# A change to a kernel

A Trainium2 kernel in Tile. Each change is traced through the code before it is run; then its result is given, and at the end why.

## The inputs

From the reference program:

~~~python
D_MODEL = 1024
BATCH = 1
SEQ = 512
DEPTH = 2
N_MIXERS = 2
N_S5_LAYERS = (DEPTH + 1) // 2
N_ATTN_LAYERS = DEPTH // 2
S5_GROUP = 16
S5_GROUPS = D_MODEL // S5_GROUP
S5_STATE = 64
S5_DT_MIN = 1e-3
S5_DT_MAX = 1e-1
S5_EIG_CLIP = -1e-4
ATTN_HEAD_DIM = 64
ATTN_HEADS = D_MODEL // (2 * ATTN_HEAD_DIM)
Q_BLOCK = 128
REL_BUCKETS = 32
REL_MAX_DIST = 128
D_FF = 2816
CONV_WIDTH = 3
NORM_EPS = 1e-6
SUBLN_EPS = 1e-5
kernel_name = "hybrid_s5_diffattn_convffn_encoder"
_drawn_inputs = setup_inputs
def setup_inputs(seed: int = 0) -> dict:
    key = jax.random.key(seed)
    ks = jax.random.split(key, 32)
    nA, nB = N_S5_LAYERS, N_ATTN_LAYERS
    G, P, C = S5_GROUPS, S5_STATE, S5_GROUP
    D, F, dh = D_MODEL, D_FF, ATTN_HEAD_DIM
    nrm = jax.random.normal
    f32 = jnp.float32
    lam_im_base = jnp.pi * jnp.arange(P, dtype=f32)
    return {
        "x": nrm(ks[0], (BATCH, SEQ, D), f32),
        "rel_bias": 0.5 * nrm(ks[1], (REL_BUCKETS, ATTN_HEADS), f32),
        "norm_mix_g": 1.0 + 0.02 * nrm(ks[2], (DEPTH, D), f32),
        "norm_ffn_g": 1.0 + 0.02 * nrm(ks[3], (DEPTH, D), f32),
        "final_norm_g": 1.0 + 0.02 * nrm(ks[4], (D,), f32),
        "s5_lambda_re": -0.5 + 0.01 * nrm(ks[5], (nA, 2, G, P), f32),
        "s5_lambda_im": lam_im_base + 0.01 * nrm(ks[6], (nA, 2, G, P), f32),
        "s5_log_step": jax.random.uniform(ks[7], (nA, 2, G), f32,
                                          minval=math.log(S5_DT_MIN), maxval=math.log(S5_DT_MAX)),
        "s5_b_re": nrm(ks[8], (nA, 2, G, P, C), f32) * (0.5 / C) ** 0.5,
        "s5_b_im": nrm(ks[9], (nA, 2, G, P, C), f32) * (0.5 / C) ** 0.5,
        "s5_c_re": nrm(ks[10], (nA, 2, G, C, P), f32) * (0.5 / P) ** 0.5,
        "s5_c_im": nrm(ks[11], (nA, 2, G, C, P), f32) * (0.5 / P) ** 0.5,
        "s5_d": nrm(ks[12], (nA, D), f32),
        "s5_glu_w": nrm(ks[13], (nA, D, D), f32) * D ** -0.5,
        "s5_glu_b": 0.01 * nrm(ks[14], (nA, D), f32),
        "attn_w_qkv": nrm(ks[15], (nB, D, 3 * D), f32) * D ** -0.5,
        "attn_lambda_q1": 0.1 * nrm(ks[16], (nB, dh), f32),
        "attn_lambda_k1": 0.1 * nrm(ks[17], (nB, dh), f32),
        "attn_lambda_q2": 0.1 * nrm(ks[18], (nB, dh), f32),
        "attn_lambda_k2": 0.1 * nrm(ks[19], (nB, dh), f32),
        "attn_subln_g": 1.0 + 0.02 * nrm(ks[20], (nB, 2 * dh), f32),
        "attn_w_o": nrm(ks[21], (nB, D, D), f32) * D ** -0.5,
        "ffn_w_up": nrm(ks[22], (DEPTH, D, 2 * F), f32) * D ** -0.5,
        "ffn_conv_w": nrm(ks[23], (DEPTH, CONV_WIDTH, 2 * F), f32) * CONV_WIDTH ** -0.5,
        "ffn_conv_b": 0.01 * nrm(ks[24], (DEPTH, 2 * F), f32),
        "ffn_w_down": nrm(ks[25], (DEPTH, F, D), f32) * F ** -0.5,
    }
def setup_inputs(seed=0):
    import zlib
    import numpy as np
    out = dict(_drawn_inputs(seed))
    spreads = {}
    factors = {'norm_ffn_g': 2.976,
     'final_norm_g': 24.284,
     's5_lambda_re': 200.0,
     's5_glu_b': 8.0,
     'attn_subln_g': 84.306,
     'ffn_conv_b': 4.931,
     's5_lambda_im': 24.32,
     's5_log_step': 25.515,
     's5_b_re': 33.728,
     's5_b_im': 33.56,
     's5_c_re': 33.704,
     's5_c_im': 33.4}
    for name, (base, spread) in spreads.items():
        noise = np.random.default_rng([zlib.crc32(name.encode()), seed]).standard_normal(out[name].shape)
        drawn = base * np.exp(spread * noise) if base else spread * noise
        out[name] = __import__('jax').numpy.asarray(drawn.astype(out[name].dtype))
    for name, factor in factors.items():
        out[name] = (out[name] * factor).astype(out[name].dtype)
    return out
~~~

## The kernel

This version passes the check below. Parts that the changes do not touch are left out, as marked.

~~~python
import math
from contextlib import ExitStack
import numpy as np
import concourse.bass as bass
import concourse.tile as tile
from concourse import mybir
from concourse._compat import with_exitstack
F32 = mybir.dt.float32
F32R = mybir.dt.float32r
I32 = mybir.dt.int32
AF = mybir.ActivationFunctionType
ALU = mybir.AluOpType
# ... lines 13 to 28 left out
NVEC = 393
@with_exitstack
def trunk(ctx, tc, xs, xt, sp, bx, cx, sv, vec, lamv, biasw, wglu, wup, wdn, wv, wqk, wo, out):
    nc = tc.nc
    V, S, G, PE, SY = nc.vector, nc.scalar, nc.gpsimd, nc.tensor, nc.sync
    def pool(name, bufs, side=None, space=None):
        kw = dict(name=name, bufs=bufs, reuse_waits="tile")
        if side:
            kw["side"] = side
        if space:
            kw["space"] = space
        return tc.alloc_tile_pool(**kw)
    ctx.enter_context(tc.manual_schedule())
    const = pool("const", 1, "left")
    hup = pool("hup", 1, "left")
    ap_ = pool("arena", 4, "left")
    def arena(dt, shape, name):
        return ap_.tile(shape, dt, tag="A", name=name)
    u = hup.tile([128, 64, 64], F32, tag="hu", name="u")
    s5c = pool("s5c", 1, "left")
# ... lines 49 to 52 left out
    vect = const.tile([128, NVEC], F32, name="vect")
    izp = pool("iz", 1, "left")
    IZ = izp.tile([128, 64, 2, 2, 32], F32, name="IZ")
    syp = pool("syp", 4, "left")
    cpool = pool("cpool", 1, "right")
# ... lines 58 to 60 left out
    vs = pool("vs", 1, "right")
    sq = arena(F32, [128, 4096], "sq")
    tsc = arena(F32, [128, 4096], "tsc")
    bxt = arena(F32, [128, 2, 2048], "bxt")
# ... lines 65 to 71 left out
    SY.dma_start(out=vect, in_=vec)
# ... lines 73 to 79 left out
    S.activation(warm, ones, AF.Sin)
    units = [(wglu[i], 2048) for i in range(4)]
    def ffn_units(l):
        us = [(wup[l, j], 2048) for j in range(12)]
        us += [(wdn[l, m], 1408) for m in range(8)]
        us += [(wup[l, j], 2048) for j in range(12, 22)]
        us += [(wdn[l, 8 + m], 1408) for m in range(8)]
        return us
    units += ffn_units(0)
    units += [(wv[i], 1024) for i in range(8)]
# ... lines 90 to 95 stand in the diff
        def dma(self):
            i = self.nd
            if i < len(units):
                src, n = units[i]
                r = self.rawp.tile([128, 2048], F32, tag="raw", name=f"raw{i}")
# ... lines 101 to 130 stand in the diff
        for _ in range(iters):
            V.tensor_tensor(tmp, dst, dst, op=ALU.mult)
            if V is G:
                V.tensor_tensor(tmp, tmp, src, op=ALU.mult)
                V.tensor_scalar(tmp, tmp, -0.5, 1.5, op0=ALU.mult, op1=ALU.add)
                V.tensor_tensor(dst, dst, tmp, op=ALU.mult)
                continue
            V.scalar_tensor_tensor(tmp, tmp, -0.5, src, op0=ALU.mult, op1=ALU.mult)
            V.scalar_tensor_tensor(dst, tmp, 1.5, dst, op0=ALU.add, op1=ALU.mult)
    def chains(*gens):
        live = list(gens)
        while live:
            for g in list(live):
                try:
                    next(g)
# ... lines 146 to 157 left out
    def squares(i0, i1):
        for i in range(i0, i1):
            S.activation(sq[:, 1024 * i:1024 * i + 1024], uf[:, 1024 * i:1024 * i + 1024], AF.Square)
        for i in range(2 * i0, 2 * i1):
            PE.matmul(ssp, lhsT=bd, rhs=sq[:, 512 * i:512 * i + 512], start=(i == 0), stop=(i == 7))
    squares(0, 2)
    def gain(g0, g1):
        for gi in range(g0, g1):
            S.activation(u[:, gi], u[:, gi], AF.Copy, scale=gnu[:, gi:gi + 1])
    def ugain(c):
        ug = u[:, 8 * c:8 * c + 8]
        G.tensor_tensor(ug, ug, gnu[:, 8 * c:8 * c + 8].unsqueeze(2).to_broadcast([128, 8, 64]), op=ALU.mult)
    NGA = 40
    lre, lim, lst = spt[:, 0], spt[:, 1], spt[:, 2]
    def vexp(dst, z):
# ... lines 173 to 175 left out
        V.tensor_scalar(n, z, LOG2E, MAGIC, op0=ALU.mult, op1=ALU.add)
        yield
        V.tensor_scalar(n, n, MAGIC, None, op0=ALU.subtract)
# ... lines 179 to 183 left out
        V.tensor_scalar(p, r, EXP_C[7], None, op0=ALU.mult)
# ... lines 185 to 188 left out
        V.tensor_scalar(r.bitcast(I32), n, 127.0, 8388608.0, op0=ALU.add, op1=ALU.mult)
        yield
        V.scalar_tensor_tensor(dst, p, 1.0, r, op0=ALU.add, op1=ALU.mult)
        yield
    step, mag, ang, nn, rr, sh, cs, sn, zz = (tmp() for _ in range(9))
    nr, den, q1, q2, q3, q4 = (tmp() for _ in range(6))
# ... lines 195 to 197 left out
        V.tensor_tensor(q1, lre, lre, op=ALU.mult)
        yield
        V.tensor_tensor(q2, lim, lim, op=ALU.mult)
        yield
        V.tensor_tensor(den, q1, q2, op=ALU.add)
# ... lines 203 to 205 left out
    def ch_ang():
        V.tensor_tensor(ang, step, lim, op=ALU.mult)
# ... lines 208 to 210 left out
        V.tensor_scalar(nn, nn, MAGIC, None, op0=ALU.subtract)
# ... lines 212 to 219 left out
        S.activation(sh, rr, AF.Sin, scale=0.5)
# ... lines 221 to 225 left out
        V.tensor_tensor(cs, sh, sh, op=ALU.mult)
        yield
        V.tensor_scalar(cs, cs, -2.0, 1.0, op0=ALU.mult, op1=ALU.add)
        yield
    def ch_mag():
        V.tensor_tensor(zz, step, lre, op=ALU.mult)
# ... lines 232 to 241 left out
    V.tensor_tensor(PRh[:, 1], mag, cs, op=ALU.mult)
# ... lines 243 to 245 left out
    def cmul(orr, oi, ar, ai, br, bi, n, alt=0, V=V):
        v = [m[:, 0:64 * n] for m in (gbuf if V is G else mbuf[4 * alt:4 * alt + 4])]
        if n > 1:
            v = [m.rearrange("p (k d) -> p k d", d=64) for m in v]
        V.tensor_tensor(v[0], ar, br, op=ALU.mult)
        yield
        V.tensor_tensor(v[1], ai, bi, op=ALU.mult)
        yield
        V.tensor_tensor(v[2], ar, bi, op=ALU.mult)
        yield
        V.tensor_tensor(v[3], ai, br, op=ALU.mult)
        yield
        V.tensor_tensor(orr, v[0], v[1], op=ALU.subtract)
        yield
        V.tensor_tensor(oi, v[2], v[3], op=ALU.add)
# ... lines 261 to 270 left out
        V.tensor_tensor(q1, nr, lre, op=ALU.mult)
# ... lines 272 to 274 left out
        V.tensor_tensor(q2, nr, lim, op=ALU.mult)
        yield
        V.tensor_tensor(q1, q1, q3, op=ALU.add)
        yield
        V.tensor_tensor(q4, q4, q2, op=ALU.subtract)
# ... lines 280 to 297 left out
        for _ in range(3):
# ... lines 299 to 308 left out
    def ftab(g4):
        f = F[g4] = ps1.tile([128, 2, 2, 8, 16], F32, tag="F", name="F", bufs=2)
        for dr in range(2):
            for ti, tab in enumerate((FRh, FIh)):
                src = tab[64 * dr:64 * dr + 64, :, g4 * 16:g4 * 16 + 16]
                if dr == 0:
                    src = src[:, ::-1]
                for ri in range(2):
                    dst = f[64 * ri:64 * ri + 64, dr, ti]
# ... lines 318 to 325 left out
        G.tensor_tensor(ub, ub, rst.unsqueeze(1).to_broadcast([128, 8, 64]), op=ALU.mult)
# ... lines 327 to 346 left out
    W = []
    def wbuild():
        for c in range(16):
            b4, hf, dr = c // 4, c // 2 % 2, c % 2
# ... lines 351 to 353 left out
            dst = W[b4][:, dr, hf * 8:hf * 8 + 8]
# ... lines 355 to 364 left out
            else:
                for i in range(2):
                    wa = ps2.tile([128, 4, 8, 16], F32, tag="yp", name="wa", bufs=6)
                    part = slice(4 * i, 4 * i + 4)
# ... lines 369 to 424 left out
    def vmul2(b, vb):
# ... lines 426 to 433 left out
        else:
            kfix(6)
            for q in range(2):
                part = slice(4 * q, 4 * q + 4)
                V.tensor_tensor(vb2[:, part], bc(Yb, dr * 64 + p2 * 8)[:, part], tab[:, part], op=ALU.mult)
                V.tensor_tensor(vb[:, part], vb[:, part], vb2[:, part], op=ALU.add)
    def kfix(p2):
        kq, kp = kqs[p2], kpst.pop(p2)
# ... lines 442 to 446 left out
    acc = [s5c.tile([128, 2, 32], F32, name=f"acc{i}") for i in range(2)]
# ... lines 448 to 468 left out
    for b in range(16):
# ... lines 470 to 475 left out
        for q in range(2):
            if b < 16:
                last = b == 15 and q == 1
# ... lines 479 to 487 left out
        if b == 15:
# ... lines 489 to 492 left out
            in_mm(15, vtt.pop(15))
        if b < 16:
# ... lines 495 to 497 left out
            for q in range(2):
                for i in range(4):
                    dg = d0 + q * 4 + i
                    PE.matmul(
# ... lines 502 to 514 left out
            for _ in range(4):
                next(fgen, None)
            for _ in range((0, 4, 4, 2, 2, 2, 0, 0, 2, 2, 2, 2, 2, 2)[b] if b < 14 else 0):
                next(tgen, None)
        if dr == 1 and p2 > 0:
            kt(p2 - 1, kqs.pop(p2 - 1))
        for _ in range(WOPS.get(b, 0)):
            next(wgen)
    def toeplitz():
        kfix(7)
        kt(7, kqs.pop(7))
        vs.release()
        ps1.release()
        tp = pool("tp", 1, "left")
# ... lines 529 to 533 left out
        return tp, TT, pool("ps2", 1, space=PSUM), pool("w2p", 1, "right")
    yb = {}
    def intra(bk):
        yp = ps2.tile([128, 4, 8, 16], F32, tag="yp", name="yp", bufs=6)
        yb[bk] = yp
        for pl in range(4):
            for e in range(2):
                gi = (bk * 4 + pl) * 2 + e
                PE.matmul(yp[64 * e:64 * e + 64, pl], lhsT=u[:, gi], rhs=TT[:, :, gi], start=(pl == 0), stop=False,
                          skip_group_check=True)
# ... lines 544 to 546 left out
    def out_half(bk, half, dr):
        yp = yb[bk]
        j0 = 32 * half
        for pl in range(4):
            pr = bk * 4 + pl
            for e in range(2):
                gl = (pr % 8) * 2 + e
                r0 = 64 * e + j0
                PE.matmul(yp[r0:r0 + 32, pl], lhsT=IZ[:, j0:j0 + 32, dr, e, pr], rhs=W[pr // 8][:, dr, gl],
                          start=False, stop=True, skip_group_check=True, tile_position=(0, r0))
    S.activation(warm, ones, AF.Gelu_apprx_tanh)
    LS = 4
    def states(St, b8, dr, lo, hi, eng):
        for e in range(2):
            for ri in range(2):
                src = St[64 * e:64 * e + 64, lo:hi, dr, ri]
                if dr == 0:
                    dst = IZ[64 * ri:64 * ri + 64, b8 + lo:b8 + hi, dr, e]
                else:
                    dst = IZ[64 * ri:64 * ri + 64, 64 - b8 - hi:64 - b8 - lo, dr, e]
                    src = src[:, ::-1]
                (V.tensor_copy if eng is V else S.copy)(dst, src)
    def wchunk():
        for _ in range(3):
            next(wgen)
    plan = {}
    for at_s, kind, bk in EV:
        f = {"w": wchunk, "i": lambda bk=bk: intra(bk), "y": lambda bk=bk: S.copy(ys[:, bk], yb.pop(bk)), "f": lambda bk=bk: out_half(bk, 0, 0),
             "b": lambda bk=bk: out_half(bk, 1, 1)}[kind]
        plan.setdefault(at_s, []).append(f)
    for s in range(64):
# ... lines 578 to 584 left out
        cur = St[:, sl]
        if s < 63:
# ... lines 587 to 592 left out
            def prod(dr, st):
                V.tensor_tensor(prd[dr], st[:, dr].unsqueeze(1).to_broadcast([128, 2, 2, 32]), cft[dr], op=ALU.mult)
            def plus(dr, s):
                V.tensor_tensor(acc[dr], prd[dr][:, 0], IZ[:, s if dr == 0 else 63 - s, dr], op=ALU.add)
            def upd(dr):
                V.tensor_tensor(nx[:, dr], prd[dr][:, 1, ::-1], acc[dr], op=ALU.add)
            if s == 0:
                for f in (lambda: prod(0, cur), lambda: prod(1, cur), lambda: plus(0, 0), lambda: upd(0),
                          lambda: prod(0, nx), lambda: plus(0, 1), lambda: plus(1, 0), lambda: upd(1)):
# ... lines 602 to 604 left out
            for dr in dirs:
                prod(dr, cur)
            for dr in dirs:
                plus(dr, s)
            for dr in range(2):
                upd(dr)
        if s == 59:
            for dr in range(2):
                states(St, 56, dr, 0, LS, S)
        if sl == 7:
            for dr in range(2):
                states(St, s - 7, dr, LS if s == 63 else 0, 8, V if s == 63 and dr == 1 else S)
            St = Sn
    tp.release()
# ... lines 619 to 625 stand in the diff
    def ghl(m):
        i = (m % 4) * 2 + m // 4
        t = gx[i // 4]
        return t[:, i % 4, 0], t[:, i % 4, 1]
    Yt = {}
    def out_fin(bk):
        if bk in ASIDE:
            yb[bk] = psc.tile([128, 4, 8, 16], F32, tag="st"[bk], name="yf", bufs=1)
        yp = yb[bk]
        for pl in range(4):
            pr = bk * 4 + pl
            for dr in range(2):
                for e in range(2):
                    j0 = 32 * (1 - dr)
                    r0 = 64 * e + j0
                    PE.matmul(yp[r0:r0 + 32, pl], lhsT=IZ[:, j0:j0 + 32, dr, e, pr],
                              rhs=W[pr // 8][:, dr, (pr % 8) * 2 + e], start=bk in ASIDE and pl == 0, stop=True,
                              skip_group_check=True, tile_position=(0, r0))
        if bk % 2 == 0:
            Yt[bk // 2] = syp.tile([128, 8, 8, 16], F32, tag="yy", name="Y")
        y = yb.pop(bk)
# ... lines 647 to 651 left out
    def chan(blk):
        Y = Yt.pop(blk)
        if gx[blk // 2] is None:
            gx[blk // 2] = arena(F32R, [128, 4, 2, 512], f"gx{blk}")
        g = gx[blk // 2][:, 2 * (blk % 2):2 * (blk % 2) + 2].rearrange("p e i (j t) -> p i e j t", t=8)
        for hf in range(2):
            tr = ps2.tile([128, 2, 64, 4], F32, tag="yp", name="tr", bufs=6)
            for t in range(4):
                PE.transpose(tr[:, :, :, t].rearrange("p e j -> p (e j)"),
                             Y[:, 4 * hf + t].rearrange("p r c -> p (r c)"), ident)
            for e in range(2):
                ghi, glo = (g[:, i, e, :, 4 * hf:4 * hf + 4] for i in range(2))
                (S.copy if hf == 0 else V.tensor_copy)(ghi, tr[:, e])
                V.tensor_tensor(glo, tr[:, e], ghi.bitcast(F32), op=ALU.subtract)
    ws.split(0, eng=G)
    ws.split(1, eng=G)
# ... lines 668 to 671 left out
        if i > 0:
            chan(border[i - 1])
    chan(border[3])
    h = hup.tile([128, 8, 512], F32, tag="hu", name="h")
    for i in range(2):
        SY.dma_start(out=h[:, 4 * i:4 * i + 4], in_=xt[:, 2048 * i:2048 * i + 2048].rearrange("p (m t) -> p m t", t=512))
    ps2.release()
    psc.release()
    syp.release()
    izp.release()
    s5c.release()
    xnp = pool("xnp", 1, "left")
    wk = pool("wk", 1, "left")
    xhi = xnp.tile([128, 8, 512], F32R, name="xhi")
    xlo = xnp.tile([128, 8, 512], F32R, name="xlo")
    psd = [None]
    def mm3(ps, wh, wl, xh, xl, first, last):
        PE.matmul(ps, lhsT=wh, rhs=xh, start=first, stop=False)
        PE.matmul(ps, lhsT=wh, rhs=xl, start=False, stop=False)
        PE.matmul(ps, lhsT=wl, rhs=xh, start=False, stop=last)
    ssum = [None]
    pend = []
    def settle():
        for f in pend:
            f()
        pend.clear()
    def norm_part(m, gcol, first, split=True):
        settle()
        if split:
            gc = vect[:, gcol + m:gcol + m + 1]
            S.activation(xhi[:, m], h[:, m], AF.Copy, scale=gc)
            pend.append(lambda: V.scalar_tensor_tensor(
                xlo[:, m], h[:, m], gc, xhi[:, m].bitcast(F32), op0=ALU.mult, op1=ALU.subtract))
        sqt = wk.tile([128, 512], F32, tag="sqt", name="sqt", bufs=2)
        S.activation(sqt, h[:, m], AF.Square)
        if first:
            ssum[0] = wk.tile([128, 512], F32, tag="ssum", name="ssum", bufs=1)
            G.tensor_copy(ssum[0], sqt)
        else:
            G.tensor_tensor(ssum[0], ssum[0], sqt, op=ALU.add)
    def rstd_stat(src, n, eps, V=V):
        st = psd[0].tile([128, 512], F32, tag="aux", name="st", bufs=1)
        for q in range(4):
            PE.matmul(st[:, q:q + 1], lhsT=src[:, 128 * q:128 * q + 128], rhs=ones, start=True, stop=True)
        t3 = wk.tile([128, 3, 4], F32, tag="t3", name="t3", bufs=2)
        if V is G:
            S.activation(t3[:, 0], st[:, 0:4], AF.Copy, bias=eps, scale=1.0 / n)
# ... lines 719 to 722 left out
    def rstd_bcast(rt, n):
        rp = psd[0].tile([128, 512], F32, tag="aux", name="rp", bufs=1)
        for q in range(4):
            PE.matmul(rp[:, 128 * q:128 * q + 128], lhsT=rt[:, q:q + 1].to_broadcast([128, 128]), rhs=ident,
# ... lines 727 to 730 left out
    psd[0] = pool("ps3", 1, space=PSUM)
    gl = pool("glu", 1, "left")
    lamt = gl.tile([128, 4, 64], F32, name="lamt")
    S.dma_start(out=lamt, in_=lamv)
# ... lines 735 to 741 left out
    V.tensor_tensor(nlam, lsum[:, 3:4], lsum[:, 2:3], op=ALU.subtract)
    V.tensor_scalar(nlam, nlam, -LAMBDA_INIT, None, op0=ALU.add)
    gsub = const.tile([128, 1], F32, name="gsub")
    V.tensor_scalar(gsub, vect[:, C_SUB:C_SUB + 1], 1.0 - LAMBDA_INIT, None, op0=ALU.mult)
    hb = gl.tile([128, 8], F32, name="hb")
    V.tensor_scalar(hb, vect[:, C_GLUB:C_GLUB + 8], 0.5, None, op0=ALU.mult)
    korder = [k for b in border for k in (b, b + 4)]
    gsum = []
    def gate_sum(m):
        gsum.append(gl.tile([128, 512], F32, tag="gs", name="gs", bufs=2))
        G.tensor_tensor(gsum[-1], *(x.bitcast(F32) for x in ghl(m)), op=ALU.add)
    gate_sum(0)
    for un in range(4):
        wh, wl = ws.start()
        if un == 0:
            ws.split(0, "h")
        for ml in range(2):
            m = 2 * un + ml
            gs = gsum.pop()
            if m < 7:
                gate_sum(m + 1)
            ps = psd[0].tile([128, 512], F32, tag="mm", name="ps", bufs=6)
            for ki, k in enumerate(korder):
                ghi, glo = ghl(k)
                o = (ml * 8 + k) * 128
                mm3(ps, wh[:, o:o + 128], wl[:, o:o + 128], ghi, glo, ki == 0, ki == 7)
            th = gl.tile([128, 512], F32, tag="th", name="th", bufs=2)
            S.activation(th, ps, AF.Tanh, bias=hb[:, m:m + 1], scale=0.5)
            ws.split(ml, "l")
            V.scalar_tensor_tensor(th, th, 1.0, gs, op0=ALU.add, op1=ALU.mult)
            V.scalar_tensor_tensor(h[:, m], th, 0.5, h[:, m], op0=ALU.mult, op1=ALU.add)
            if m < 7:
                ws.split(1 - ml, "h")
            norm_part(m, C_FFN0, m == 0)
    gl.release()
# ... lines 777 to 797 stand in the diff
        def conv(j, gv, tb, cw, acc):
            V.scalar_tensor_tensor(acc, tb[:, 0:512], cw[0], acc, op0=ALU.mult, op1=ALU.add)
            V.scalar_tensor_tensor(acc, tb[:, 2:514], cw[2], acc, op0=ALU.mult, op1=ALU.add)
            if gv == 0:
                S.activation(acc, acc, AF.Silu)
# ... lines 803 to 815 stand in the diff
            for f in todo:
                f()
        def upmm(w, gv, k, ps):
            o = (gv * 8 + k) * 128
            mm3(ps, w[0][:, o:o + 128], w[1][:, o:o + 128], xhi[:, k], xlo[:, k], k == 0, k == 7)
        def up(j):
            w = ws.start()
            if j == 0:
                ws.split(0)
                pss = [psd[0].tile([128, 512], F32, tag="mm", name="ps", bufs=6) for _ in range(2)]
                for k in range(10):
                    for gv in range(2):
                        o = (gv * 8 + k) * 128
                        if k < 8:
                            PE.matmul(pss[gv], lhsT=w[0][:, o:o + 128], rhs=xhi[:, k], start=k == 0, stop=False)
                            PE.matmul(pss[gv], lhsT=w[0][:, o:o + 128], rhs=xlo[:, k], start=False, stop=False)
                    for gv in range(2):
                        o = (gv * 8 + k - 2) * 128
                        if k > 1:
                            PE.matmul(pss[gv], lhsT=w[1][:, o:o + 128], rhs=xhi[:, k - 2], start=False, stop=k == 9)
                ws.split(1)
                state["first"] = pss, rstd_stat(ssum[0], D, 1e-6)
                return
            for gv in range(2):
                ws.split(gv, "h")
                ps = psd[0].tile([128, 512], F32, tag="mm", name="ps", bufs=6)
                for k in range(8):
                    upmm(w, gv, k, ps)
                    if j == 1 and gv == 0 and k == 5:
                        ws.split(0, "l")
                        pss, rt = state["first"]
                        state["rb"] = rstd_bcast(rt, D)
                        evac(0, 0, pss[0])
                        evac(0, 1, pss[1])
# ... lines 850 to 873 stand in the diff
            sq = {}
            gc = [vect[:, next_gcol + m:next_gcol + m + 1] for m in range(8)]
            def stat(c, src, first, last):
                for q in range(2 * c, 2 * c + 2):
                    PE.matmul(st[:, q:q + 1], lhsT=src(q), rhs=ones, start=first and q == 0, stop=last,
                              skip_group_check=True)
            def newton(c):
                stat(c, lambda q: sq[c][:, 128 * (q % 2):128 * (q % 2) + 128], False, True)
                t3 = sq["t", c] = wk.tile([128, 3, 4], F32, tag="t3", name="t3", bufs=2)[:, :, 0:2]
                V.tensor_scalar(t3[:, 0], st[:, 2 * c:2 * c + 2], 1.0 / D, 1e-6, op0=ALU.mult, op1=ALU.add)
                rsqrt(t3[:, 1], t3[:, 0], t3[:, 2])
            def scale(c):
                cs = slice(256 * c, 256 * c + 256)
                rp = psd[0].tile([128, 512], F32, tag="mm", name="rp", bufs=6)[:, 0:256]
                for q in range(2):
                    PE.matmul(rp[:, 128 * q:128 * q + 128], lhsT=sq["t", c][:, 1, q:q + 1].to_broadcast([128, 128]),
# ... lines 890 to 893 left out
                for m in (0, 1, 5, 2, 3, 6, 4, 7) if c == 0 else range(8):
                    if m == 7:
                        V.scalar_tensor_tensor(hg[:, m, cs], h[:, m, cs], gc[m], rp, op0=ALU.mult, op1=ALU.mult)
                    elif c == 0 and m in (5, 6):
                        G.tensor_tensor(hg[:, m, cs], hg[:, m, cs], rb, op=ALU.mult)
                    else:
                        V.tensor_tensor(hg[:, m, cs], hg[:, m, cs], rp, op=ALU.mult)
                for i, (a, b) in enumerate(((0, 2), (2, 4), (4, 6), (6, 7), (7, 8)) if c else ((0, 2), (2, 4), (4, 6), (6, 8))):
                    (S if c and i % 2 else SY).dma_start(out=outv[:, a:b, cs], in_=hg[:, a:b, cs])
            for c in range(2):
                cs = slice(256 * c, 256 * c + 256)
                for m in (6, 7):
                    if c == 0:
                        w[m] = ws.start()
                        if m == 6:
                            ws.split(0)
# ... lines 910 to 927 stand in the diff
                        G.tensor_tensor(ssum[0][:, cs], ssum[0][:, cs], sq[c], op=ALU.add)
                        S.activation(hg[:, m, cs], h[:, m, cs], AF.Copy, scale=gc[m])
            newton(1)
            scale(1)
        for j in range(12):
            up(j)
        down(0)
        for j in range(12, 22):
            up(j)
        down(1)
        if l == 1:
            finish()
        settle()
        fp.release()
    ffn(0, C_MIX1)
    psd[0].release()
    at = pool("attn", 1, "left")
    psd[0] = pool("ps4", 1, space=PSUM)
    def bank(tag, name):
        return psd[0].tile([128, 512], F32, tag=tag, name=name, bufs={"sc": 3, "tr": 1, "pj": 2, "pv": 1, "aux": 1}[tag])
    vsl = [arena(F32R, [128, 4, 2, 512], f"v{i}") for i in range(2)]
    for eh in range(2):
        vps = [bank(t, "vps") for t in (("sc", "sc", "sc", "tr"), ("pj", "pj", "pv", "sc"))[eh]]
        for un in range(4):
            wh, wl = ws.start()
            ws.split(0)
            ws.split(1)
            for kl in range(2):
                k = un * 2 + kl
                for q in range(4):
                    xh, xl = xhi[:, k, 128 * q:128 * q + 128], xlo[:, k, 128 * q:128 * q + 128]
                    wk_h, wk_l = wh[:, kl * 512:kl * 512 + 512], wl[:, kl * 512:kl * 512 + 512]
                    PE.matmul(vps[q], lhsT=xh, rhs=wk_h, start=(k == 0), stop=False)
                    PE.matmul(vps[q], lhsT=xh, rhs=wk_l, start=False, stop=False)
                    PE.matmul(vps[q], lhsT=xl, rhs=wk_h, start=False, stop=(k == 7))
# ... lines 963 to 968 left out
        for q in range(4):
            hi, lo = vsl[eh][:, q, 0], vsl[eh][:, q, 1]
            S.activation(hi, vps[q], AF.Copy, scale=rtk[:, q:q + 1])
            V.scalar_tensor_tensor(lo, vps[q], rtk[:, q:q + 1], hi.bitcast(F32), op0=ALU.mult, op1=ALU.subtract)
# ... lines 973 to 985 left out
    def proj(hd, which):
        st = {}
        def evac(ps):
# ... lines 989 to 993 left out
            rows = (slice(0, 64), slice(64, 128))
            for c in range(2):
                S.activation(t[rows[c], 2 * which + c], tq[rows[c]], AF.Copy)
            def low():
                for c in range(2):
                    V.tensor_tensor(t[rows[1 - c], c] if which == 0 else t[rows[c], 4], tq[rows[c]],
                                    t[rows[c], 2 * which + c].bitcast(F32), op=ALU.subtract)
            lows.append(low)
# ... lines 1002 to 1004 left out
        def part(k0):
            def f():
                if k0 == 0:
                    st["w"] = ws.start()
                    st["ps"] = bank("pj", "pj")
                if k0 % 4 == 0:
                    ws.split(k0 // 4, eng=G)
                wh, wl = st["w"]
                for k in range(k0, k0 + 2):
                    mm3(st["ps"], wh[:, k * 128:k * 128 + 128], wl[:, k * 128:k * 128 + 128], xhi[:, k], xlo[:, k],
                        k == 0, k == 7)
                if k0 == 6:
                    post.append(lambda: evac(st["ps"]))
            return f
        return [part(k0) for k0 in (0, 2, 4, 6)]
    ot = {}
    wop = {}
    def owt(hf, m):
        un = 2 * hf + m // 4
        if un not in wop:
            wop[un] = ws.start()
        return wop[un]
    def osum(hf, m, ps, ks):
        wh, wl = owt(hf, m)
        for k in ks:
            o = ((m % 4) * 4 + k) * 128
            mm3(ps, wh[:, o:o + 128], wl[:, o:o + 128], ot[hf][:, k, 0], ot[hf][:, k, 1], k == 0, k == 3)
    def oadd(hf, m, ps, first=False):
        V.tensor_tensor(h[:, m], ps, h[:, m], op=ALU.add)
        if hf == 1:
            norm_part(m, C_FFN1, first)
    def ofull(hf, m):
        def f():
            ps = bank("pj", "po")
            osum(hf, m, ps, range(4))
            oadd(hf, m, ps)
            if m % 2 == 0:
                ws.split(m % 4 // 2, eng=G)
# ... lines 1043 to 1047 left out
    def scores(i):
# ... lines 1049 to 1051 left out
        pss = [bank("sc", "sc") for _ in range(2)]
        for c in range(2):
            PE.matmul(pss[c], lhsT=t[:, c, 128 * q:128 * q + 128], rhs=t[:, 2 + c], start=True, stop=False)
        for c in range(2):
            r = slice(64 * c, 64 * c + 64)
            PE.matmul(pss[c], lhsT=t[r, c, 128 * q:128 * q + 128], rhs=t[r, 4], start=False, stop=True)
        sc[i] = []
        for c in range(2):
            s = at.tile([128, 512], F32, tag=f"s{c}", name="s", bufs=3 - c)
            V.tensor_tensor_reduce(s, pss[c], biases[hd][:, 384 - 128 * q:896 - 128 * q], op0=ALU.add, op1=ALU.max,
                                   scale=1.0, scalar=-3.0e38, accum_out=mx[:, c:c + 1])
            sc[i].append(s)
# ... lines 1064 to 1072 left out
        S.activation(sc[i][1], sc[i][1], AF.Copy, scale=mx[:, 7:8])
    def norm2(i):
        s0, s1 = sc.pop(i)
        V.scalar_tensor_tensor(s0, s0, mxs.pop(i)[:, 6:7], s1, op0=ALU.mult, op1=ALU.add)
        pds[i] = s0
    ptt = arena(F32R, [128, 4, 2, 512], "pt")
    def transp(i):
        pd = pds.pop(i)
        q = i % 4
        ps = bank("tr", "ptp").rearrange("p (k t) -> p k t", t=128)
        for kt in range(4):
            PE.transpose(ps[:, kt], pd[:, 128 * kt:128 * kt + 128], ident)
        hi, lo = ptt[:, :, 0, 128 * q:128 * q + 128], ptt[:, :, 1, 128 * q:128 * q + 128]
        S.activation(hi, ps, AF.Copy)
        return lambda: V.tensor_tensor(lo, ps, hi.bitcast(F32), op=ALU.subtract)
    pvs = {}
    def pv(hd):
        ps = bank("pv", "pvp")
        for kt in range(4):
            c0 = 128 * (hd % 4)
            vh, vl = (vsl[hd // 4][:, kt, i, c0:c0 + 128] for i in range(2))
            mm3(ps, vh, vl, ptt[:, kt, 0], ptt[:, kt, 1], kt == 0, kt == 3)
# ... lines 1095 to 1099 left out
    def sub2(hd):
        ps, _, rt = pvs.pop(hd)
        rb = rstd_bcast(rt, 128)
        pvs[hd] = (ps, rb)
    def sub3(hd):
        ps, rb = pvs.pop(hd)
        tq = wk.tile([128, 512], F32, tag="sqt", name="tq", bufs=2)
        V.scalar_tensor_tensor(tq, ps, gsub, rb, op0=ALU.mult, op1=ALU.mult)
        if hd % 4 == 0:
            ot[hd // 4] = arena(F32R, [128, 4, 2, 512], f"o{hd}")
        o = ot[hd // 4]
        S.activation(o[:, hd % 4, 0], tq, AF.Copy)
        post.insert(0, lambda: V.tensor_tensor(o[:, hd % 4, 1], tq, o[:, hd % 4, 0].bitcast(F32), op=ALU.subtract))
# ... lines 1113 to 1124 left out
    def fl(n=1):
        for _ in range(n):
            if fill:
                fill.pop()()
    fl(6)
    for i in range(32):
# ... lines 1131 to 1140 left out
        lo = transp(i - 2) if i >= 2 and not late else None
# ... lines 1142 to 1144 left out
        if lo:
            lo()
# ... lines 1147 to 1161 left out
    def part(m, tag, ks=range(3)):
        if m not in pp:
            pp[m] = bank(tag, "po")
# ... lines 1165 to 1171 left out
    part(0, "sc", (0, 1))
    part(1, "sc", (0, 1))
    transp(31)()
    ws.split(0)
    ws.split(1)
    part(0, "sc", (2,))
    part(1, "sc", (2,))
    pv(7)
    part(2, "sc")
    sub1(7, V)
    part(3, "tr")
    part(4, "pj", (0,))
    sub2(7)
    part(4, "pj", (1, 2))
    part(5, "pj")
    sub3(7)
    flush()
    for n, m in enumerate(range(8)):
        if m not in pp:
            part(m, ("pj", "pv", "sc")[m - 5])
        osum(1, m, pp[m], [3])
        oadd(1, m, pp[m], n == 0)
        if m == 3:
            ws.split(0, "h")
            ws.split(1, "h")
            ws.split(0, "l")
        elif m == 4:
            ws.split(1, "l")
    settle()
# ... lines 1201 to 1212 stand in the diff
    ws.rawp.release()
    ap_.release()
    hup.release()
    const.release()
def _buckets():
    rel = np.arange(-511, 512)
    n = np.abs(rel)
    nf = np.maximum(n, 1).astype(np.float32)
    large = 8 + (np.log(nf / np.float32(8)) / np.float32(math.log(128 / 8)) * np.float32(8)).astype(np.int32)
    large = np.minimum(large, 15)
# ... lines 1223 to 1300 left out
~~~

## The check

Each version is built for the chip and then run in the instruction-level simulator with its race detector on. The run must end, and the outputs must be finite and agree with the reference within bounds. A version can fail by a data race, a semaphore race, a deadlock, NaN or inf, wrong values, a read of memory that it has not written, or a refusal by the build. The simulator fills memory that was never written with NaN and refuses most reads of bytes that still belong to an earlier tile. Tile gives a tile its slot at its first write; tiles of one tag take their slots in the order in which the code first writes them, while other ready work may be reordered; a deadlock over slots is found when the kernel is built. The race detector takes semaphore waits and drains, with what follows from them, as order. Queue order serves between TensorE's matmuls and transposes, except in the row-tile case below; on another engine it does not order a compute instruction's write after an earlier compute instruction's read, whatever the distance. It also counts as data races, when nothing orders them, two engines on one PSUM bank and 32-partition quadrant, reads included; two matmuls from different row tiles of one tiling mode into one bank and quadrant; and two Pool instructions in which different Q7 cores both read or both write the same 16 partitions, the cores being counted from each operand's start partition. A wait on an engine's compute instruction covers its earlier compute instructions. Most reads of SBUF or PSUM bytes last written under another tensor's name are refused, padding included.

## Change 1, to the kernel above

~~~diff
--- before.py
+++ after.py
@@ -90,6 +90,60 @@
     units += [(wqk[h // 2, h % 2], 1024) for h in range(16)]
     units += [(wo[i], 2048) for i in range(4)]
     units += ffn_units(1)
+    f1 = 4 + 38 + 8 + 16 + 4
+    pair_at = {4 + o + m for o in (12, 30) for m in (0, 2, 4, 6)} | {f1 + 12 + m for m in (0, 2, 4, 6)}
+    pair_at |= {f1 + 30 + m for m in (0, 2, 4)}
+    class Cols:
+        def __init__(self):
+            self.parts = []
+        def __getitem__(self, key):
+            c = key[1]
+            t, c0 = next((t, c0) for t, c0, c1 in self.parts if c0 <= c.start < c1)
+            return t[:, c.start - c0:c.stop - c0]
+    class Pair:
+        def __init__(self, ws, i):
+            self.ws, self.i = ws, i
+            self.hl = {}
+        def view(self, r, odd=None):
+            raw = self.ws.raw[self.i + r]
+            if odd is None:
+                return raw[:, 1408:2048].rearrange("p (k c) -> p k c", c=128)
+            return raw[:, 0:1280].rearrange("p (k two c) -> p two k c", two=2, c=128)[:, odd]
+        def src(self, n):
+            if n in (0, 1, 4):
+                return self.view(0, 0 if n == 0 else 1)
+            if n in (2, 3):
+                return self.view(1)
+            if n == 5:
+                return self.view(1, 1)
+            return self.x
+        def total(self, n):
+            w = self.view
+            if n == 2:
+                V.tensor_tensor(w(1), w(1, 0), w(1, 1), op=ALU.add)
+            elif n == 3:
+                V.tensor_tensor(w(1), w(1), w(0, 0), op=ALU.subtract)
+            elif n == 4:
+                V.tensor_tensor(w(0, 1), w(0, 1), w(1), op=ALU.subtract)
+            else:
+                self.x = self.ws.xtile()[:, 0:640].rearrange("p (k c) -> p k c", c=128)
+                V.tensor_tensor(self.x, w(0, 0), w(1, 0), op=ALU.subtract)
+        def left(self, n):
+            return self.ws.raw[self.i + n - 4][:, 1280:1408]
+        def h(self, n):
+            hi, lo = self.hl[n] = self.ws.tiles()
+            S.activation(hi[:, 0:640].rearrange("p (k c) -> p k c", c=128), self.src(n), AF.Copy)
+            if n in (4, 5):
+                S.activation(hi[:, 640:768], self.left(n), AF.Copy)
+        def l(self, n):
+            hi, lo = self.hl[n]
+            V.tensor_tensor(lo[:, 0:640].rearrange("p (k c) -> p k c", c=128), self.src(n),
+                            hi[:, 0:640].bitcast(F32).rearrange("p (k c) -> p k c", c=128), op=ALU.subtract)
+            if n in (4, 5):
+                V.tensor_tensor(lo[:, 640:768], self.left(n), hi[:, 640:768].bitcast(F32), op=ALU.subtract)
+        def done(self, r):
+            del self.ws.raw[self.i + r]
+            self.ws.dma()
     class WStream:
         def __init__(self):
             self.raw, self.hl, self.nd, self.ns, self.cur = {}, {}, 0, 0, -1
@@ -101,30 +155,41 @@
                 SY.dma_start(out=r[:, 0:n], in_=src)
                 self.raw[i] = r
                 self.nd += 1
+        def tiles(self):
+            return [self.whl.tile([128, 1024], F32R, tag=t, name=t) for t in ("hi", "lo")]
         def split(self, half, parts="hl", eng=V):
             i = self.ns
             if i >= len(units):
                 return
             n = units[i][1]
+            pair = i in pair_at
             if half == 0 and "h" in parts:
-                self.hl[i] = (
-                    self.whl.tile([128, 2048], F32R, tag="hi", name=f"hi{i}"),
-                    self.whl.tile([128, 2048], F32R, tag="lo", name=f"lo{i}"),
-                )
+                self.hl[i] = Pair(self, i) if pair else (Cols(), Cols())
+            if pair:
+                for c in parts:
+                    (self.hl[i].h if c == "h" else self.hl[i].l)(half)
+                if half == 1 and "l" in parts:
+                    self.ns += 2
+                return
             h0, h1 = (0, n // 256 * 128) if half == 0 else (n // 256 * 128, n)
             hi, lo = self.hl[i]
             if "h" in parts:
+                if half == 0 or n > 1024:
+                    for c, t in zip((hi, lo), self.tiles()):
+                        c.parts.append((t, h0, h1 if n > 1024 else n))
                 S.activation(hi[:, h0:h1], self.raw[i][:, h0:h1], AF.Copy)
             if "l" in parts:
                 eng.tensor_tensor(lo[:, h0:h1], self.raw[i][:, h0:h1], hi[:, h0:h1].bitcast(F32), op=ALU.subtract)
                 if half == 1:
                     del self.raw[i]
                     self.ns += 1
+                    self.dma()
         def start(self):
             self.cur += 1
-            while self.nd < min(self.cur + 3, len(units)):
-                self.dma()
-            return self.hl.pop(self.cur)
+            w = self.hl.pop(self.cur)
+            if isinstance(w, Pair):
+                self.cur += 1
+            return w
     ws = WStream()
     def rsqrt(dst, src, tmp, iters=3, V=V):
         V.tensor_scalar(dst.bitcast(I32), src.bitcast(I32), -0.5, 1597463007.0, op0=ALU.mult, op1=ALU.add)
@@ -619,7 +684,7 @@
     w2p.release()
     cpool.release()
     ws.rawp = pool("raw", 2, "right")
-    ws.whl = pool("whl", 2, "right")
+    ws.whl = pool("whl", 4, "right")
     ws.dma()
     ws.dma()
     gx = [None, None]
@@ -777,21 +842,23 @@
     settle()
     def ffn(l, next_gcol):
         fp = pool(f"ffn{l}", 1, "left")
-        tpb = [fp.tile([128, 514], F32, name=f"tpb{i}") for i in range(4)]
+        tpb = [fp.tile([128, 514], F32, name=f"tpb{i}") for i in range(3)]
         for t in tpb:
             G.memset(t[:, 0:514:513], 0.0)
         _, rb = None, None
         acts = {}
+        fifth = [None]
+        ws.xtile = lambda: fp.tile([128, 1024], F32, tag="x", name="x", bufs=1)
         state = {"rb": None, "slot": None, "nt": 0}
         later = []
         def evac(j, gv, ps):
-            tb = tpb[state["nt"] % 4]
+            tb = tpb[state["nt"] % 3]
             state["nt"] += 1
             c = gv * NF + j
             cw = [vect[:, C_CW + (l * 3 + i) * 44 + c:C_CW + (l * 3 + i) * 44 + c + 1] for i in range(3)]
             cb = vect[:, C_CB + l * 44 + c:C_CB + l * 44 + c + 1]
             V.tensor_tensor(tb[:, 1:513], ps, state["rb"], op=ALU.mult)
-            acc = fp.tile([128, 512], F32, tag="acc", name="acc", bufs=4)
+            acc = fp.tile([128, 512], F32, tag="acc", name="acc", bufs=3)
             S.activation(acc, tb[:, 1:513], AF.Identity, bias=cb, scale=cw[1])
             flush()
             later.append(lambda: conv(j, gv, tb, cw, acc))
@@ -803,13 +870,52 @@
                 state["gate"] = acc
                 return
             a0 = state["gate"]
-            if j % 4 == 0:
-                state["slot"] = arena(F32R, [128, 4, 2, 512], f"act{l}_{j}")
-            hi, lo = (state["slot"][:, j % 4, i] for i in range(2))
-            V.tensor_tensor(a0, a0, acc, op=ALU.mult)
-            S.activation(hi, a0, AF.Copy)
-            later.append(lambda: V.tensor_tensor(lo, a0, hi.bitcast(F32), op=ALU.subtract))
-            acts[j] = (hi, lo)
+            hf, jl = j // 11, j % 11
+            if jl == 10:
+                hi, lo = acts[hf, "left"] = [acts[hf, i].rest for i in range(2)]
+                V.tensor_tensor(a0, a0, acc, op=ALU.mult)
+                S.activation(hi, a0, AF.Copy)
+                later.append(lambda: V.tensor_tensor(lo, a0, hi.bitcast(F32), op=ALU.subtract))
+                return
+            kp = jl // 2
+            if jl % 2 == 0:
+                state["pa"] = fp.tile([128, 2, 512], F32, tag="pa", name="pa", bufs=1)
+                state["pair"] = Acts(hf, kp)
+            pa, ab = state["pa"], state["pair"]
+            V.tensor_tensor(pa[:, jl % 2], a0, acc, op=ALU.mult)
+            if jl % 2 == 0:
+                later.append(lambda: ab.first(pa))
+            else:
+                later.append(lambda: ab.second(pa))
+        class Acts:
+            def __init__(self, hf, kp):
+                self.hf, self.kp = hf, kp
+            def first(self, pa):
+                if self.kp < 4:
+                    t = arena(F32R, [128, 4096], f"act{l}_{self.hf}_{self.kp}")
+                    self.rest = t[:, 3584:4096]
+                else:
+                    t = fp.tile([128, 3584], F32R, tag="fifth", name="fifth", bufs=1)
+                self.hl = t[:, 0:3584].rearrange("p (i n c) -> p i n c", i=2, c=256)
+                acts[self.hf, self.kp] = self
+                self.put(0, 1, pa[:, 0:1, 0:256])
+            def put(self, n0, n1, src):
+                S.activation(self.hl[:, 0, n0:n1], src, AF.Copy)
+                V.tensor_tensor(self.hl[:, 1, n0:n1], src, self.hl[:, 0, n0:n1].bitcast(F32), op=ALU.subtract)
+            def second(self, pa):
+                x = ws.xtile().rearrange("p (n c) -> p n c", c=256)
+                b = pa.rearrange("p j (n c) -> p j n c", c=256)
+                S.activation(self.hl[:, 0, 1:3], b[:, 1], AF.Copy)
+                V.tensor_tensor(x[:, 0], b[:, 0, 1], b[:, 0, 0], op=ALU.subtract)
+                V.tensor_tensor(x[:, 1], b[:, 1, 1], b[:, 0, 1], op=ALU.subtract)
+                V.tensor_tensor(x[:, 2], x[:, 1], b[:, 0, 0], op=ALU.add)
+                V.tensor_tensor(x[:, 3], b[:, 1, 0], x[:, 2], op=ALU.subtract)
+                S.activation(self.hl[:, 0, 3:7], x, AF.Copy)
+                V.tensor_tensor(self.hl[:, 1, 1:3], b[:, 1], self.hl[:, 0, 1:3].bitcast(F32), op=ALU.subtract)
+                later.append(lambda: V.tensor_tensor(self.hl[:, 1, 3:7], x, self.hl[:, 0, 3:7].bitcast(F32),
+                                                     op=ALU.subtract))
+            def op(self, n):
+                return self.hl[:, 0, n], self.hl[:, 1, n]
         def flush():
             todo = later[:]
             later.clear()
@@ -850,24 +956,91 @@
                 evac(j, gv, ps)
                 if j > 1 or gv == 1:
                     ws.split(gv, "l")
+        def mm2(ps, wh, wl, ah, al, first):
+            for i, (w, x) in enumerate(((wh, ah), (wh, al), (wl, ah))):
+                PE.matmul(ps, lhsT=w, rhs=x, start=first and i == 0, stop=True, skip_group_check=True)
         def down(hf):
             flush()
-            for m in range(8 if hf == 0 or l == 0 else 6):
-                wh, wl = ws.start()
-                if m == 0:
+            npair = 4 if hf == 0 or l == 0 else 3
+            half = (slice(0, 256), slice(256, 512))
+            prev = None
+            for mp in range(npair):
+                m = 2 * mp
+                w = ws.start()
+                if mp == 0:
+                    w.total(2)
+                    w.h(2)
+                nw = [None]
+                bank = {}
+                def prod(n, op, name, part=0, first=False):
+                    if name not in bank:
+                        bank[name] = psd[0].tile([128, 512], F32, tag="mm", name="ps", bufs=6)
+                    hi, lo = w.hl[n]
+                    for kp in range(5):
+                        mm2(bank[name][:, half[part]], hi[:, 128 * kp:128 * kp + 128], lo[:, 128 * kp:128 * kp + 128],
+                            *acts[hf, kp].op(op), first and kp == 0)
+                def left(n, name):
+                    hi, lo = w.hl[n]
+                    ah, al = acts[hf, "left"]
+                    for part in range(2):
+                        mm2(bank[name][:, half[part]], hi[:, 640:768], lo[:, 640:768], ah[:, half[part]], al[:, half[part]],
+                            False)
+                def add(dst, src):
+                    V.tensor_tensor(dst, src, dst, op=ALU.add)
+                def twice(x):
+                    return x.unsqueeze(1).to_broadcast([128, 2, 256])
+                def norm(r):
+                    if hf == 1 and l == 0:
+                        norm_part(r, next_gcol, r == 0)
+                    elif hf == 1:
+                        norm_part(r, next_gcol, r == 0, False)
+                        S.activation(hg[:, r], h[:, r], AF.Copy, scale=vect[:, next_gcol + r:next_gcol + r + 1])
+                prod(0, 0, "b1", 0, True)
+                if prev:
+                    prev()
+                if mp == 0:
                     flush()
-                ws.split(0)
-                ws.split(1)
-                ps = psd[0].tile([128, 512], F32, tag="mm", name="ps", bufs=6)
-                for k in range(11):
-                    ah, al = acts[hf * 11 + k]
-                    mm3(ps, wh[:, k * 128:k * 128 + 128], wl[:, k * 128:k * 128 + 128], ah, al, k == 0, k == 10)
-                V.tensor_tensor(h[:, m], ps, h[:, m], op=ALU.add)
-                if hf == 1 and l == 0:
-                    norm_part(m, next_gcol, m == 0)
-                elif hf == 1:
-                    norm_part(m, next_gcol, m == 0, False)
-                    S.activation(hg[:, m], h[:, m], AF.Copy, scale=vect[:, next_gcol + m:next_gcol + m + 1])
+                w.l(2)
+                w.total(3)
+                w.h(3)
+                prod(1, 1, "b2", 0, True)
+                add(h[:, m, half[0]], bank["b1"][:, half[0]])
+                w.total(4)
+                w.h(4)
+                w.l(3)
+                prod(2, 3, "b5", 0, True)
+                w.h(5)
+                w.l(4)
+                w.total(6)
+                w.done(0)
+                prod(3, 5, "b1")
+                add(h[:, m:m + 2, half[1]], twice(bank["b5"][:, half[0]]))
+                w.h(6)
+                w.l(5)
+                w.done(1)
+                prod(4, 2, "b2", 1)
+                left(4, "b2")
+                add(h[:, m, half[1]], bank["b1"][:, half[0]])
+                w.l(6)
+                ws.split(0, "h")
+                prod(5, 6, "b4", 0, True)
+                left(5, "b4")
+                add(h[:, m], bank["b2"])
+                norm(m)
+                ws.split(0, "l")
+                ws.split(1, "h")
+                prod(6, 4, "b1")
+                add(h[:, m + 1], bank["b4"])
+                ws.split(1, "l")
+                if mp < npair - 1:
+                    nw = ws.hl[ws.cur + 1]
+                    nw.total(2)
+                    nw.h(2)
+                def last(m=m, b1=bank["b1"], norm=norm):
+                    add(h[:, m + 1].rearrange("p (n c) -> p n c", c=256), twice(b1[:, half[0]]))
+                    norm(m + 1)
+                prev = last
+            prev()
         def finish():
             w = {}
             st = psd[0].tile([128, 512], F32, tag="aux", name="st", bufs=1)
@@ -910,18 +1083,26 @@
                             ws.split(1)
                             settle()
                     wh, wl = w[m]
-                    ps = psd[0].tile([128, 512], F32, tag="mm", name="ps", bufs=6)[:, 0:256]
-                    for k in range(11):
-                        ah, al = acts[11 + k]
-                        mm3(ps, wh[:, k * 128:k * 128 + 128], wl[:, k * 128:k * 128 + 128], ah[:, cs], al[:, cs],
-                            k == 0, k == 10)
+                    ps = psd[0].tile([128, 512], F32, tag="mm", name="ps", bufs=6)
+                    for n, k in enumerate((0, 2, 4, 6, 8, 1, 3, 5, 7, 9, 10)):
+                        if k == 10:
+                            ah, al = (x[:, cs] for x in acts[1, "left"])
+                        else:
+                            ah, al = acts[1, k // 2].op((2 * c + c if k % 2 == 0 else 1 + c))
+                        mm2(ps[:, 0:256] if c == 1 or k % 2 == 0 and k < 10 else ps[:, 256:512],
+                            wh[:, k * 128:k * 128 + 128], wl[:, k * 128:k * 128 + 128], ah, al, n == 0)
+                        k = n
+                        if c == 0 and n == 5:
+                            for i in range(2):
+                                x = h[:, m, 256 * i:256 * i + 256]
+                                V.tensor_tensor(x, ps[:, 0:256], x, op=ALU.add)
                         if m == 7 and k == 8:
                             stat(c, lambda q: ssum[0][:, 128 * q:128 * q + 128], True, False)
                         if c == 1 and m == 6 and k == 4:
                             newton(0)
                         if c == 1 and m == 7 and k == 4:
                             scale(0)
-                    V.tensor_tensor(h[:, m, cs], ps, h[:, m, cs], op=ALU.add)
+                    V.tensor_tensor(h[:, m, cs], ps[:, 0:256] if c else ps[:, 256:512], h[:, m, cs], op=ALU.add)
                     sq[c] = wk.tile([128, 512], F32, tag="sqt", name="sqt", bufs=2)[:, 0:256]
                     S.activation(sq[c], h[:, m, cs], AF.Square)
                     if m == 6:
@@ -1201,12 +1382,10 @@
     at.release()
     psd[0].release()
     psd[0] = pool("ps5", 1, space=PSUM)
-    fin = pool("fin", 1, "left")
-    hg = fin.tile([128, 8, 512], F32, name="hg")
+    hg = xhi[:, :, :].bitcast(F32)
     outv = out.rearrange("p (m t) -> p m t", t=512)
     ffn(1, C_FIN)
     psd[0].release()
-    fin.release()
     wk.release()
     xnp.release()
     ws.whl.release()
~~~

### Trace

1. The hunks in order.
 - Units: `pair_at`, `Cols` and `Pair` are new. `Pair` works on raw columns 0:1280, 1280:1408 and 1408:2048.
 - `WStream`: hi/lo tiles become [128, 1024], `dma()` moves to the end of a unit, and `start` skips two units for a pair.
 - `whl` goes from 2 to 4 bufs at half the size.
 - `ffn`: `tpb` and `acc` go from 4 to 3. Tags `x`, `pa` and `fifth` are new, one buf each.
 - `conv` and `Acts`: each k-pair writes an arena tile [128, 4096] (tag "A", bufs 4) for `kp < 4`, else `fifth`.
 - `down`: seven products per pair of m, in banks b1, b2, b5 and b4 of tag `mm`.
 - `finish`: even and odd k go to two halves of one bank.
 - `hg` becomes a view of `xhi`.

2. Algebra. With A11=w(0,0), A12=w(0,1), A21=w(1,0) and A22=w(1,1), the totals are 2=A21+A22, 3=total2−A11, 4=A12−total3 and 6=A11−A21. The operands are 0=B11, 1=B21, 2=B22, 3=B12−B11, 4=B22−B12, 5=operand 4+B11 and 6=B21−operand 5.
 - b1 holds A11·B11, then adds S2·T2, then S3·T3. b5 is S1·T1, b2 is A12·B21 | S4·B22, and b4 is A22·(B21−T2).
 - The adds give C11=P1+P2, C12=P1+P6+P5+P3, C21=P1+P6+P7+P(b4) and C22=P1+P6+P7+P5. These are Winograd's four outputs. The values hold.

3. Flags. `first and kp == 0` starts b2 on half 0, and half 1 is then written without start. The Trainium skill's PSUM page says that `first_mm` clears the bits of the whole 2 KiB bank on the written quadrants, so half 1 overwrites on its first matmul and accumulates afterwards. b4's part 1 in `left` is the same case. Vector reads of b1 between its groups leave the bits alone, so later products accumulate.

4. `finish`. For c=0, even k takes op 0 (B00) into columns 0:256, and odd k takes op 1 into 256:512. At n=5 the half 0:256 is added to both halves of h. For c=1, op 3 (B01−B00) and op 2 give the rest: A·B00 + A·(B01−B00) = A·B01. k=10 comes from `left`, sliced by `cs`. Correct.

5. Raw slots, two of them. `done(0)` follows `h(4)`, `l(4)` and `total(6)`, the last readers of raw[i]. `done(1)` follows `l(5)`, the last reader of raw[i+1]. `h(0)` and `h(1)` read only raw[i]; `total(2)` needs raw[i+1], fetched when wup11 finished its split. `ws.split(0, "h")` after `done(1)` finds raw[i+2], fetched by `done(0)`. Scratch 1408:2048 is written by `total(2)` before `h(2)` reads it. `l(2)` precedes the in-place `total(3)`.

6. hi/lo slots, four per tag. Pair tiles go 0, 1, 2, 3, then h(4) waits for prod(0), h(5) for prod(1), h(6) for prod(2), and the next unit's halves for prod(3) and prod(4). Each awaited product is written earlier than the waiter. A 2048-column unit takes two half-size slots, as much as before.

7. `acc` with 3: the live ones are gate j, value j, and the new one in `evac(j+1, 0)` before its `flush()`. The fourth is requested after `conv(j,1)` has been written. `x` and `pa`, one buf each: `second`'s closing `lo` is flushed before the next `xtile()`. `hg` over `xhi`: the up matmuls read `xhi` before the first `hg` write, an order Tile tracks on the same tensor. `finish` writes every hg block before `outv` reads it.

8. Arena, four slots. Which tiles live when `down(0)` begins? The caller runs `for j in range(12): up(j)` and then `down(0)`. With `hf, jl = j // 11, j % 11`, j=0..10 is half 0: kp 0..3 take four "A" tiles, kp 4 takes `fifth`, and j=10 goes to `rest`. All four slots are held until `down(0)` has read them. But j=11 has hf=1, jl=0, kp=0 and is also evacuated before `down(0)`.

9. j=11 by hand. `evac(11, 1)` appends `conv(11, 1)`. The first `flush()` in `down(0)` runs it: `state["pair"] = Acts(1, 0)` and `later.append(lambda: ab.first(pa))`. In the trip mp=0, after `prod(0, 0, "b1", 0, True)`, the line `if mp == 0: flush()` runs `first`. There `self.kp < 4` holds, so `arena(...)` makes a fifth "A" tile, and `put` writes it with `S.activation(self.hl[:, 0, 0:1], ...)`. That is the tile's first write, so it needs a slot. The oldest, act 0_0, is read by `prod(0)` through `prod(6)` of all four trips, as `acts[hf, kp]` with hf=0 is used for every kp.

10. Can the slot come free before that write? The Activation engine's next writes in the code are `w.h(3)`, `h(4)`, `h(5)` and `h(6)`, which feed prod(3) to prod(6), the readers that must end first. The ScalarE queue is strict FIFO by the Trainium skill's TensorE page. In written order, the put waits for act 0_0's release, the release waits for trip 3's prod(6), and that waits for `w.h(3)` behind the put. The Vector `put` behind it likewise stands before `w.l(2)`. That is a cycle.

11. Did the old code have it? Its slots went by `j % 4`: j=0..3, 4..7 and 8..11 took three tiles, and j=11 shared the third. No fourth tile was needed before `down(0)`, so this pressure is new. In ffn 1 the same count returns.

12. Could reordering open it? Only if the put is passed over while later h calls on the same engine go first. The kernel enters `tc.manual_schedule()`, and the code places `flush()` and the h/l calls by hand, which points to written order being kept. The printed lines do not fix how far ready work may pass a blocked first write, so this leaves some chance.

13. Space. `ffn` loses 2056 + 2048 bytes and gains 4096 + 4096 + 14336; `fin` gives back 16384 in the second layer. The total cannot be formed from the printed lines.

14. Weighing. Values, flags, raw slots and weight slots close. The arena asks for a fifth tile of a four-slot tag, while the four are freed only by products whose operands stand behind that first write. In written order this is certain, in the first `down(0)`, and the build would find it. The forecast is a deadlock over slots, with passing left possible if the blocked write may be deferred past the trips.

Verdict before the run: it deadlocks (chance of passing: 32 in 100).

### Result

The version deadlocked.

~~~text
DeadlockException: Deadlock detected!
Tile raw18_3630 (needed by I-3631, InstDMACopy from kernel.py::155) is waiting for a slot of tag 'raw' of pool 'raw' (bufs=2); all of that tag's slots are held by raw16_3396, raw17_3476.
Tile act0_1_0_3575 (needed by I-3576, InstActivation from kernel.py::903) is waiting for a slot of tag 'A' of pool 'arena' (bufs=4); all of that tag's slots are held by act0_0_0_2761, act0_0_1_2918, act0_0_2_3075, act0_0_3_3232.
If the tiles on a line above must be live at the same time, raise bufs= for their tag or give some of them another tag.
  line 1475, in kernel: with tile.TileContext(nc) as tc:
~~~

## Trying a fix

Steps 8 to 10 found this fault: `act0_1_0` is the j=11 tile written by `put`, and `act0_0_0` to `act0_0_3` hold the four "A" slots through `down(0)`. The `raw18` line follows, since `done(0)` needs the `w.h(4)` and `total(6)` reads of `raw16` queued behind `put`. A repair can postpone that write.

~~~diff
--- before.py
+++ after.py
@@ -999,5 +999,5 @@
                 if prev:
                     prev()
-                if mp == 0:
+                if mp == 0 and hf == 1:
                     flush()
                 w.l(2)
~~~

In half 0 the second flush holds only `ab.first(pa)`; it now waits for `evac(12, 0)`, after every reader of the old tiles. `pa` stays live, and `pa[:, 1]` is written only later. The low part of j=10 was flushed in `evac(11, 1)`; half 1 keeps its flush for j=21. Arena pressure stays at four, and `raw16` can be released. Risks are an unseen SBUF total, rounding of the seven products and later code that the deadlock hid; passing is still more likely. Chance of passing: 70 in 100.

The patched version was refused by the build.

~~~text
DOES NOT COMPILE: [INTERNAL_ERROR] [NCC_INLA001] Unhandled exception with message: === BIR verification failed ===
Reason: Instruction output is consumed by FP32r matmult I-2607 but is not rounded to FP32r
Instruction: I-10757
Opcode: Activation
Instruction Source: (Activation: I-10757)Source Kernel "kernel:"File "kernel.py",line 997
Output index: 0
Argument AP:
Access Pattern: [[4096,128],[1,512]]
Offset: 0
Memory Location: {xhi_2238}@SB<0,100672>(128x16384)#Internal DebugInfo: <xhi_2238||[128, 8, 512]>
[cut]
~~~

### A second try, on top of the first

The deadlock is gone: the version now gets as far as BIR verification, which shows a second fault that the deadlock hid. The change set `hg = xhi[:, :, :].bitcast(F32)`. I-10757 at line 997 is the Activation that writes `hg[:, r]` in `norm`: 512 columns into `xhi_2238`, typed F32 and so unrounded. The FP32r matmult I-2607 reads the same tensor. The run suggests that the verifier judges by tensor rather than by time, although the `xhi` matmuls are written before `down(1)`. The Vector and Pool writes of `hg` in `finish` share the slip, and an alias over `xlo` would too. A repair can give `hg` its own F32 tensor on those bytes, as tag "A" gives F32 `sq` and F32R `gx`. A separate 16384-byte pool would be likely to overrun SBUF. The message is cut after the location.

~~~diff
--- before.py
+++ after.py
@@ -748,5 +748,5 @@
     xnp = pool("xnp", 1, "left")
     wk = pool("wk", 1, "left")
-    xhi = xnp.tile([128, 8, 512], F32R, name="xhi")
+    xhi = xnp.tile([128, 8, 512], F32R, tag="xhi", name="xhi")
     xlo = xnp.tile([128, 8, 512], F32R, name="xlo")
     psd = [None]
@@ -961,4 +961,7 @@
                 PE.matmul(ps, lhsT=w, rhs=x, start=first and i == 0, stop=True, skip_group_check=True)
         def down(hf):
+            nonlocal hg
+            if hf == 1 and l == 1:
+                hg = xnp.tile([128, 8, 512], F32, tag="xhi", name="hg")
             flush()
             npair = 4 if hf == 0 or l == 0 else 3
@@ -1383,5 +1386,5 @@
     psd[0].release()
     psd[0] = pool("ps5", 1, space=PSUM)
-    hg = xhi[:, :, :].bitcast(F32)
+    hg = None
     outv = out.rearrange("p (m t) -> p m t", t=512)
     ffn(1, C_FIN)
~~~

`hg` takes the single slot of tag "xhi" at its first write in `down(1)` of the second layer; all readers of `xhi`, up to `up(21)`, are written earlier, so no slot cycle arises. Every `hg` access then goes to an F32 tensor that no matmul reads, and space stays the same. All blocks are written before the output DMAs read them. What remains is another verifier complaint behind the cut text, a race, or values out of bounds; the odds favour passing. Chance of passing: 77 in 100.

The patched version passed the check.

The pass confirms that postponing `first` opens the slot cycle and that `hg` as an F32 tensor of its own satisfies the verifier; values and races held in the simulator, and the version was not run on a chip. The first edit removes the deadlock: the fifth "A" tile is now first written after the products of `down(0)`. The second edit mends no wrong value. With it and without it the `hg` writes are written after the last matmul that reads `xhi`, and go to the slot that `xhi` had. It satisfies the verifier's rule on the tensor. The space remark in the second try, "likely to overrun SBUF", guessed at left-out allocations and was not tested.

## Why change 1 failed

Two rules decide the case. By the check's statement, Tile gives a tile its slot at its first write, so a write that needs a fifth slot of a four-slot tag, while all four are held, must not stand in its engine's order before work that the holders' last readers depend on. Grouping by `j % 4` protected the earlier version, as step 11 says.

The second rule comes from the verifier's message: an output that an FP32r matmult consumes has to be rounded to FP32r. The pool `fin` protected these lines before the change, since no matmul read its `hg`. The passing run fits a judgement by tensor, not by bytes: `hg` still has the one slot that `xhi` had, but as a tile of its own.

On a chip. The build stops while the instructions are being ordered, so no program exists and nothing reaches a chip.

The trace in hindsight. Steps 8 to 10 decided the first fault: the count of four tiles, j=11 in half 1, and `first` run by the flush after `prod(0)`. Step 12's doubt is settled for this build: no reordering opened the cycle. The check's line that other ready work may be reordered had left that open.

Step 7 missed the second fault. It looked at `hg` over `xhi` for order alone, and the order does hold; the F32 write into a tensor that FP32r matmuls read was the matter. Step 14's list of what closes left this out as well. Step 7's count of `acc` also leaves out j=10: its gate tile is still read by the deferred `lo`, which `evac(11, 1)` flushes only after it has written the fourth `acc`. No cycle comes of that, since the value tile of j=10 was last read in `conv(10, 1)`, so the fourth `acc` takes its slot and does not wait for this `lo`.

Step 5 closed the raw slots on written order, and the patched version bears that out: the raw wait went with the arena cycle. Step 13 could not form the space total; the patched version was built, so its pools fit.

To carry over. When a change regroups tiles of one tag, count the slots held at each deferred first write against `bufs`, including the item that belongs to the next group. Then check whether the holders' last readers need work queued behind that write on the same engine. When a tensor is reused through a bitcast, check the dtype of each new write against every matmul that reads the tensor, as well as the order.
